# A change to a kernel

A Trainium2 kernel in raw Bass. Each change is traced through the code before it is run; then its result is given, and at the end why.

## The inputs

From the reference program:

~~~python
D_MODEL = 1024
BATCH = 1
SEQ = 256
DEPTH = 2
HEAD_DIM = 64
N_FOX = 6
N_DSA = 5
N_SB = 5
N_IDX_HEADS = 8
IDX_DIM = 64
TOPK_MAX = 256
N_MEM = 256
N_CA_HEADS = 4
CA_HEAD_DIM = 128
D_FF = 2816
ROPE_THETA = 10000.0
Q_BLOCK = 128
NORM_EPS = 1e-6
N_BRANCH = 3
HALF_STEP = 0.5
FGATE_BIAS_OFFSET = 3.0
FOX_W = N_FOX * HEAD_DIM
DSA_W = N_DSA * HEAD_DIM
SB_W = N_SB * HEAD_DIM
CA_W = N_CA_HEADS * CA_HEAD_DIM
IN_SPLITS = (3 * FOX_W, N_FOX, 3 * DSA_W, N_IDX_HEADS * IDX_DIM, IDX_DIM, N_IDX_HEADS, 3 * SB_W, N_BRANCH * D_MODEL)
D_IN = 3 * FOX_W + N_FOX + 3 * DSA_W + N_IDX_HEADS * IDX_DIM + IDX_DIM + N_IDX_HEADS + 3 * SB_W + N_BRANCH * D_MODEL
MIX_WIDTH = D_MODEL
SSD_HEADS = 8
SSD_HEAD_DIM = 64
SSD_INNER = SSD_HEADS * SSD_HEAD_DIM
SSD_GROUPS = 2
SSD_STATE = 128
SSD_CONV = 4
SSD_CHUNK = 256
SSD_XBC = SSD_INNER + 2 * SSD_GROUPS * SSD_STATE
SC_HEADS = 4
SC_HEAD_DIM = 64
SC_WIDTH = SC_HEADS * SC_HEAD_DIM
SC_CONV = 3
NSA_HEADS = 4
NSA_HEAD_DIM = 64
def setup_inputs(seed=0):
    out = dict(first_inputs(seed))
    for name, value in second_inputs(seed + 1).items():
        if name != "x":
            out[name + "_2"] = value
    return out
def setup_inputs(seed=0):
    import zlib
    import numpy as np
    out = dict(_drawn_inputs(seed))
    spreads = {}
    factors = {'ca_norm': 6.855,
     'mem_norm': 6.093,
     'ssd_d_2': 5.052,
     'ssd_norm_w_2': 3.205,
     'cmp_k_pos_2': 64.0,
     'cmp_v_pos_2': 28.475,
     'ffn_norm_w_2': 3.147,
     'ffn_conv_b_2': 3.199,
     'final_norm_w_2': 8.691,
     'ffn2_norm': 3.374}
    for name, (base, spread) in spreads.items():
        noise = np.random.default_rng([zlib.crc32(name.encode()), seed]).standard_normal(out[name].shape)
        drawn = base * np.exp(spread * noise) if base else spread * noise
        out[name] = jnp.asarray(drawn.astype(out[name].dtype))
    for name, factor in factors.items():
        out[name] = (out[name] * factor).astype(out[name].dtype)
    return out
~~~

## The kernel

This version passes the check below. Parts that the changes do not touch are left out, as marked.

~~~python
import numpy as np
import concourse.bass as bass
from concourse import mybir
import itertools
from contextlib import ExitStack
F32 = mybir.dt.float32
I32 = mybir.dt.int32
ALU = mybir.AluOpType
ACT = mybir.ActivationFunctionType
AX = mybir.AxisListType
P = 128
D = 1024
S = 256
# ... lines 14 to 17 left out
N_FOX, N_DSA, N_SB, N_IDX = 6, 5, 5, 8
FOX_W, DSA_W, SB_W = N_FOX * HD, N_DSA * HD, N_SB * HD
CA_H, CA_W = 4, 512
# ... lines 21 to 28 left out
TRI = S + P
# ... lines 30 to 39 left out
SSD_H, SSD_W = 8, 512
# ... lines 41 to 47 left out
NSA_H = 4
# ... lines 49 to 97 left out
class Banks:
    def __init__(self, n, where):
        self.n, self.where, self.queue = n, where, [(b, None) for b in range(4)]
    def count(self, entries):
        for i in range(entries):
            b, last = self.queue[i]
            if isinstance(last, str):
# ... lines 105 to 111 stand in the diff
    def take(self, kind, releaser="dve_released"):
        b, _ = self.queue.pop(0)
        self.queue.append((b, releaser))
        self.where.setdefault(kind, []).append(b)
        return b
    def widen(self):
        self.queue[:0] = [(b, None) for b in range(4, 8)]
    def narrow(self):
        self.count(len(self.queue))
# ... lines 121 to 124 left out
        self.queue = [(b, r) for b, r in self.queue if b < 4]
# ... lines 126 to 128 left out
        self.queue = [(b, None) for b, _ in self.queue]
    def released(self, name="dve_released"):
        return self.n.value(name) + sum(r == name for _, r in self.queue)
def build(nc, io, out, plan, found):
# ... lines 133 to 135 left out
    with ctx:
        ctx.enter_context(nc.allow_non_contiguous_dma(reason="a few broadcast vectors"))
        def sb(name, shape, dt=F32):
            return ctx.enter_context(nc.sbuf_tensor(name, shape, dt))
# ... lines 140 to 152 left out
        gains = sb("gains", [P, 96])
        vecs2 = sb("vecs2", [P, DEPTH, 274])
        rows1 = sb("rows1", [P, P])
# ... lines 156 to 163 left out
        bank = [ctx.enter_context(nc.psum_tensor(f"bank{i}", [P, 512], F32)) for i in range(8)]
# ... lines 165 to 167 left out
        ident = K("ident")
# ... lines 169 to 197 left out
        nsc, npT = cw(T, 2 * NSA_H, S), cw(2 * NSA_H, TRI)
# ... lines 199 to 219 left out
        mT, cbT, xdt, zE = cg(SSD_H, TRI), cg(2, TRI), cg(T, SSD_W), cg(4, S)
# ... lines 221 to 248 left out
        sem = {name: ctx.enter_context(nc.semaphore(name)) for name in (
            [f"weights_in{r}" for r in range(RING)]
            + ["ident_in", "x_in0", "x_in1", "consts_in",
               "gains_in", "rows1_in", "rows2_in", "bcast_in",
               "positions_in", "mem_in",
               "down_used",
# ... lines 255 to 289 left out
        def seen(engine, kind):
            i = seen_at.get((engine, kind), 0)
            seen_at[engine, kind] = i + 1
            return bank[where[kind][i]]
# ... lines 294 to 311 left out
        SLOTS2C = [X2[2:4], X2[4:6], X2[6:8]]
# ... lines 313 to 315 left out
        EARLY = 4
# ... lines 317 to 328 stand in the diff
            return gains[:, 16 * i + 8 * l + c:16 * i + 8 * l + c + 1]
# ... lines 330 to 333 left out
        def tile_parts(tiles):
            parts = []
            for j, (_, _, cols) in enumerate(tiles):
# ... lines 337 to 359 left out
        class Loader:
# ... lines 361 to 375 left out
            def down(self, w, l, rows, order=None):
                slots = -(-rows // (2 * P))
                tail = slots - tail_of(slots)
                for k in range(slots):
                    r = self.slot(("down_used", 1) if k < tail else ("acc_done", 4 if k == tail else 0))
                    v = ring[r][:, :].rearrange("p (c n) -> p c n", n=D)
                    first = P * order[2 * k] if order else 2 * P * k
# ... lines 383 to 390 left out
            def first(self, w_gu, between):
                r = self.slot(("up_done", 2))
                v = ring[r][:, :].rearrange("p (c n) -> p c n", n=S)
                for half, done in enumerate(("first_in", f"weights_in{r}")):
                    for a, o in ((0, 0), (P, D_FF)):
                        self.sp.dma_start(v[:, 4 * half:4 * half + 4, a:a + P],
                                          w_gu[0, 512 * half:512 * half + 512, o:o + P]
                                          .rearrange("(c p) n -> p c n", p=P)).then_inc(sem[done], 16)
                    if half == 0:
                        between()
            def ffn_s(self, w_gu, w_down, l, between=None, early=EARLY_S):
                for f in range(early - EARLY_S if between else 0, N_F):
                    self.cols(w_gu, l, [(0, f * P, P), (P, f * P + D_FF, P)],
                              ("up_done", 2) if f < early else ("product_done", 7))
                    if between and f == RING - 1:
# ... lines 406 to 412 stand in the diff
                self.down_s(w_down, l, PASS2, ALONE)
# ... lines 414 to 503 left out
        class Slots:
            def __init__(self, n):
                self.n, self.g = n, 0
            def next(self, loads):
                r = self.g % RING
                self.g += 1
                name = f"weights_in{r}"
                self.r, self.loaded = r, (name, self.n(name, 16 * loads))
                return ring[r][:, :], (sem[name], self.loaded[1])
# ... lines 513 to 517 left out
        def _(pe):
            n = Counts()
            banks = Banks(n, where)
            slots = Slots(n)
            def free(kind, releaser="dve_released"):
                last = banks.oldest()
                if last:
                    pe.wait_ge(sem[last[0]], last[1])
                return bank[banks.take(kind, releaser)]
# ... lines 527 to 544 left out
            def norm_step(tile):
                two = two_norms[0]
                sums_at, factors_at = (0.5 if late[0] else 0), (1.5 if two else 1)
                if x_turned[0]:
                    sums_at, factors_at = 1, 1.5
                if tile == sums_at:
                    if x_turned[0]:
                        pe.wait_ge(sem["x_kept"], 4)
                    pe.wait_ge(sem["sums_ready"], n("sums_ready"))
                    for src, a in ((hT, 0), (a4, T)) if two else ((hT, 0),):
# ... lines 555 to 560 stand in the diff
                        n("rstd_done", 2)
                        pe.wait_ge(sem["rstd2_done"], n("rstd2_done"))
                    else:
                        pe.wait_ge(sem["rstd_done"], n("rstd_done"))
                    for src, a in ((rstd, 0), (rstd2, S)) if two else ((rstd, 0),):
                        for t in range(T):
                            mm = pe.matmul(bank[5][:, a + t * P:a + (t + 1) * P], src[:, t:t + 1].to_broadcast([P, P]),
                                           ident, start=True, stop=True)
                    mm.then_inc(sem["rstd_spread"], 1)
                    two_norms[0] = late[0] = x_turned[0] = False
            x_turned = [True]
# ... lines 572 to 575 left out
            class Down:
# ... lines 577 to 586 left out
                def load(self, s):
                    view, loaded = slots.next(2 if self.rows(2 * s + 1) < P else 1)
                    pe.wait_ge(*loaded)
# ... lines 590 to 610 left out
            def down(src, chunks, ready, last_rows=P):
                d = Down(src, range(chunks), last_rows)
                n_slots = -(-chunks // 2)
                first = 2 * (n_slots - tail_of(n_slots))
# ... lines 615 to 618 left out
            def proj(tiles_all):
                for i, tiles in enumerate(pairs(tiles_all)):
                    view, loaded = slots.next(len(tile_parts(tiles)))
                    view = view.rearrange("p (c n) -> p c n", n=S)
                    pe.wait_ge(*loaded)
# ... lines 624 to 630 left out
                            .then_inc(sem["proj_done"], 1)
                        norm_step(k)
            def tokens(loads, width, src, kind="proj_done", releaser="dve_released"):
                view, loaded = slots.next(loads)
                view = view.rearrange("p (c n) -> p c n", n=S)
                pe.wait_ge(*loaded)
                for t in range(T):
                    b = free(kind, releaser)
                    tok(b, t, view, width, src).then_inc(sem[kind], 1)
            def gate_tiles(count):
                for _ in range(count // 2):
                    view, loaded = slots.next(1)
                    view = view.rearrange("p (c n) -> p c n", n=S)
                    pe.wait_ge(*loaded)
# ... lines 645 to 682 left out
            def first_tiles(view, loaded):
# ... lines 684 to 695 left out
                pe.wait_ge(*loaded)
# ... lines 697 to 700 left out
                        if c == 6:
                            mm.then_inc(sem["up_done"], 1)
# ... lines 703 to 709 stand in the diff
                    if f == 0 and x_turned[0]:
                        first_tiles(view, loaded)
                        continue
                    pe.wait_ge(*loaded)
                    for half in range(2):
                        b = free("up_done")
                        up(b, view, half * P, P, xg, first=(f == 0 and half == 0), tile=2 * f + half)\
# ... lines 717 to 722 stand in the diff
                    i = len(sum_slots)
                    s1, s2, s3, s4 = sums_of(i, P, 4)
                    ra, rb, rc = (bank[k][:, 0:P] for k in SETS[f % 2])
                    b11, b12, b21, b22 = hT[:, 0:4, 0:P], hT[:, 0:4, P:S], hT[:, 4:8, 0:P], hT[:, 4:8, P:S]
                    t1, t2, t3, t4 = (Th[:, k, :, :] for k in range(4))
                    pe.wait_ge(sem["sums_made"], i + 1)
                    if f > early:
                        pe.wait_ge(sem["gu_ready"], gu0 + f - 1)
# ... lines 731 to 737 stand in the diff
                        between(f)
                down_s(PASS, lambda: pe.wait_ge(sem["gu_ready"], gu0 + N_F - 1))
                banks.all_free()
# ... lines 741 to 748 stand in the diff
                        mm = pe.matmul(out_, a[:, c, :], b_[:, c, :], start=(start and c == 0), stop=(c == 3),
                                       skip_group_check=True)
                    mm.then_inc(sem["product_done"], 1)
# ... lines 752 to 757 stand in the diff
                    for half in range(2 if f < 21 else 1):
                        b = free("up_done")
                        up(b, view, half * P, P, xg, first=(p == 0 and half == 0)).then_inc(sem["up_done"], 1)
# ... lines 761 to 767 stand in the diff
                    ra, rb, rc = (bank[k][:, 0:P] for k in SETS[1 - q % 2])
                    b11, b12, b21, b22 = hT[:, 0:4, 0:P], hT[:, 0:4, P:S], hT[:, 4:8, 0:P], hT[:, 4:8, P:S]
                    t1, t2, t3, t4 = (Th[:, k, :, :] for k in range(4))
                    pe.wait_ge(sem["sums_made"], i + 1)
                    if q == 1:
                        pe.wait_ge(sem["dve_released"], banks.released())
                    if q >= 2:
                        pe.wait_ge(sem["gate_ready"], gate0 + EARLY2 + q - 1)
                        pe.wait_ge(sem["snapped"], snap0 + 5 * (q - 1))
# ... lines 777 to 781 left out
                def read(tiles):
                    pe.wait_ge(sem["gate_ready"], gate0 + len(ORDER2) - tiles)
                    pe.wait_ge(sem["snapped"], snap0 + 5 * (last_ - tiles))
                down_s(PASS2, lambda: read(1), lambda: read(0), lambda: pe.wait_ge(sem["gu_ready"], gu0 + len(ORDER2)),
# ... lines 786 to 791 left out
            def down_s(passes, first_banks, second_banks=None, all_gu=None, alone=()):
                tg0, pairs_ = n.value("tg_ready"), passes[-1][-1] + 1
                for half in range(2):
# ... lines 795 to 798 left out
                    for js in passes:
                        view, _ = slots.next(2 + 2 * len(alone) if js == passes[-1] else 2)
                        a11, a12, a21, a22 = blocks_down(slots.r, len(js))
# ... lines 802 to 807 left out
                        def product(name, where_, part, k):
                            j = js[k]
                            moving = dict(P1=guT[:, 2 * j, 0:P], P2=guT[:, 2 * j + 1, 0:P], P3=guT[:, 2 * j + 1, P:S],
                                          P4=Tg[:, j, 3, :], P5=Tg[:, j, 0, :], P6=Tg[:, j, 1, :], P7=Tg[:, j, 2, :])[name]
                            for m in range(2):
                                mm = pe.matmul(bank[4 * half + where_][:, S * part + P * m:S * part + P * (m + 1)],
                                               stat[name][:, k, P * m:P * (m + 1)], moving,
                                               start=(j == 0 and part == 0 and m == 0), stop=(j == pairs_ - 1),
                                               skip_group_check=True)
                            return mm
# ... lines 818 to 858 left out
                            last[i].then_inc(sem["attn_done"], 1)
# ... lines 860 to 877 left out
                pe.matmul(b[:, S + 8:S + 16], incl, lf[:, 1, :], start=False, stop=True).then_inc(sem["attn_done"], 1)
            def spread_row(out_, h, p0, rows_, w, start, stop):
                return pe.matmul(out_, ident[p0:p0 + rows_, p0 + h:p0 + h + 1].to_broadcast([rows_, P]),
                                 lf_sums[p0:p0 + rows_, 0:w], start=start, stop=stop, skip_group_check=True)
            def attention1():
                pe.wait_ge(sem["dve_released"], banks.released() - T)
# ... lines 884 to 896 left out
                      .then_inc(sem["attn_done"], 1)
# ... lines 898 to 905 left out
                        .then_inc(sem["attn_done"], 1)
# ... lines 907 to 926 left out
                    pe.wait_ge(sem["act_released"], kept + 2 * i + 2)
# ... lines 928 to 931 left out
                        .then_inc(sem["attn_done"], 1)
# ... lines 933 to 943 left out
                    pe.wait_ge(sem["act_released"], kept + min(2 * i + 2, N_DSA))
# ... lines 945 to 948 left out
                        .then_inc(sem["attn_done"], 1)
                outputs_kept = banks.released()
                wide = banks.narrow()
                for m in range(C):
                    if m % 2 == 0:
                        view, loaded = slots.next(10)
                        view = view.rearrange("p (m k n) -> p m k n", m=2, k=C)
                        pe.wait_ge(*loaded)
# ... lines 957 to 960 left out
                    mm.then_inc(sem["proj_done"], 1)
                    if m == 0:
                        pe.wait_ge(sem["dve_released"], outputs_kept)
# ... lines 964 to 971 left out
                          .then_inc(sem["proj_done"], 1)
# ... lines 973 to 975 left out
            def memory():
                pe.wait_ge(sem["memg_ready"], n("memg_ready"))
                for j in range(2):
                    view, loaded = slots.next(1)
                    view = view.rearrange("p (c n) -> p c n", n=S)
                    pe.wait_ge(*loaded)
                    for i in range(2):
                        b = free("proj_done")
                        up(b, view, i * P, P, memG).then_inc(sem["proj_done"], 1)
# ... lines 985 to 987 left out
                for j in range(2):
                    view, loaded = slots.next(1)
                    view = view.rearrange("p (c n) -> p c n", n=S)
                    pe.wait_ge(*loaded)
                    for i in range(2):
                        b = free("proj_done")
                        up(b, view, i * P, P, hT).then_inc(sem["proj_done"], 1)
                queries = banks.released()
                for i in range(2):
                    pe.wait_ge(sem["dve_released"], queries - 2 + 2 * i)
# ... lines 998 to 1003 left out
                        mm.then_inc(sem["attn_done"], 1)
# ... lines 1005 to 1014 left out
                kept = banks.released("act_released") - CA_H
                for h in range(CA_H):
                    pe.wait_ge(sem["act_released"], kept + h + 1)
                    b = free("attn_done")
# ... lines 1019 to 1021 left out
                    mm.then_inc(sem["attn_done"], 1)
# ... lines 1023 to 1035 stand in the diff
                            b = free(kind, releaser)
                            up(b, view, j * P, P, xg if early else hT, first=(name == "sc" and i == 0),
                               tile=i if early else None)\
                                .then_inc(sem[kind], 1)
                            if early:
                                norm_step(i)
                def pair_heads(products):
                    bs = [free("attn_done") for _ in range(2)]
# ... lines 1044 to 1047 left out
                                mm.then_inc(sem["attn_done"], 1)
# ... lines 1049 to 1060 left out
                pe.wait_ge(sem["dve_released"], banks.released() - 2)
# ... lines 1062 to 1071 left out
                for half in range(2):
                    view, loaded = slots.next(2)
                    view = view.rearrange("p (j n) -> p j n", n=P)
                    pe.wait_ge(*loaded)
# ... lines 1076 to 1084 left out
                tiles_of(SLOTS2C[0:1])
                pe.wait_ge(sem["cmp_kept"], n("cmp_kept"))
                b = free("attn_done")
                pe.matmul(b[:, 0:32], cmpG, K("fold"), start=True, stop=True).then_inc(sem["attn_done"], 1)
                decay_sums()
                tiles_of(SLOTS2C[1:2])
                pe.wait_ge(sem["operand_ready"], n("operand_ready"))
                b = free("attn_done")
# ... lines 1093 to 1102 stand in the diff
                    for h in range(NSA_H):
                        a = (t * 2 + h // 2) * 16
# ... lines 1105 to 1107 left out
                            mm.then_inc(sem["attn_done"], 1)
                tiles_of(SLOTS2Z[0:1], "gate_done", "act_released")
# ... lines 1110 to 1114 left out
                    mm.then_inc(sem["attn_done"], 1)
# ... lines 1116 to 1120 left out
                      .then_inc(sem["attn_done"], 1)
# ... lines 1122 to 1127 left out
                                   for h in (2 * i, 2 * i + 1)]).then_inc(sem["attn_done"], 1)
                out_ = Down(yT, OUT2)
# ... lines 1130 to 1141 left out
                pe.wait_ge(sem["act_released"], banks.released("act_released"))
# ... lines 1143 to 1148 left out
                        .then_inc(sem["attn_done"], 1)
# ... lines 1150 to 1155 left out
                mm.then_inc(sem["attn_done"], 1)
# ... lines 1157 to 1163 left out
                mm.then_inc(sem["attn_done"], 1)
                out_.chunk(3)
                scaled = n.value("operand_ready")
                out_.tail(4, lambda k: (sem["operand_ready"], scaled + k - 3))
                n("operand_ready", 4)
            layer = [0]
            def keep_busy(products_):
                for _ in range(products_):
                    pe.matmul(bank[7][:, 0:S], b4[:, 0, 0:P], b4[:, 0, :], start=True, stop=True)
            def x_turn(half):
                pe.wait_ge(sem[f"x_in{half}"], 16)
                for k in (2 * half, 2 * half + 1):
                    for m in (2 * k, 2 * k + 1):
                        for t in range(T):
                            mm = pe.transpose(acc(m)[:, t * P:(t + 1) * P], x_in[:, t, m * P:(m + 1) * P], ident)
# ... lines 1179 to 1181 left out
            keep_busy(5)
            pe.wait_ge(sem["ident_in"], 16)
            pe.wait_ge(sem["gains_in"], 16)
# ... lines 1185 to 1194 stand in the diff
                if l == 0:
                    pe.wait_ge(sem["consts_in"], 16)
# ... lines 1197 to 1214 left out
                mm.then_inc(sem["attn_done"], 1)
# ... lines 1216 to 1240 left out
        def _(act):
# ... lines 1242 to 1256 left out
                       .then_inc(sem["act_released"], 1)
            def exps(*parts):
                act.wait_ge(sem["exp_in"], n("exp_in"))
                for v in parts:
                    ins = act.activation(v, v, ACT.Exp)
                ins.then_inc(sem["exp_out"], 1)
            def exps_less_max(p, t, heads, w):
                act.wait_ge(sem["exp_in"], n("exp_in"))
                for h in range(heads):
                    ins = act.activation(p[:, t, h, 0:w], p[:, t, h, 0:w], ACT.Exp, bias=neg_max[:, t, h:h + 1],
                                         accum_out=exp_sum[:, t, h:h + 1])
                ins.then_inc(sem["exp_out"], 1)
            def sigmoids(*parts):
                act.wait_ge(sem["sigmoid_in"], n("sigmoid_in"))
# ... lines 1271 to 1279 left out
                        act.wait_ge(sem["proj_done"], done)
# ... lines 1281 to 1289 left out
                n("proj_done", tiles)
                for _ in range(tiles):
                    seen("act", "proj_done")
            def not_kept(banks_):
                n("attn_done", banks_)
                for _ in range(banks_):
                    seen("act", "attn_done")
# ... lines 1297 to 1309 left out
                       .then_inc(sem["act_released"], 1)
            def ffn_s(between=None, early=EARLY_S):
# ... lines 1312 to 1320 left out
                for f in range(early, N_F):
# ... lines 1322 to 1324 left out
                    for k, (product, src) in enumerate(((1, ra), (2, rc), (3, ra), (5, ra))):
                        if k == 3:
                            silu(f - 1)
                        act.wait_ge(sem["product_done"], p0 + product)
# ... lines 1329 to 1333 left out
            def ffn2_s(l):
# ... lines 1335 to 1365 left out
                for p in range(EARLY2, len(ORDER2) + 1):
# ... lines 1367 to 1370 left out
                    def snap(k, product, src):
                        if p < len(ORDER2):
                            act.wait_ge(sem["product_done"], p0 + product)
# ... lines 1374 to 1388 left out
                    if p < len(ORDER2):
                        act.wait_ge(sem["product_done"], p0 + 7)
                        act.activation(b4[:, p % 4, 0:P], ra, ACT.Copy).then_inc(sem["snapped"], 1)
# ... lines 1392 to 1444 left out
            for l in range(DEPTH):
# ... lines 1446 to 1459 left out
                exps(zS[:, :, :])
                gate_tiles(6, 6)
                for t in range(T):
                    exps_less_max(sc, t, N_FOX, P * (t + 1))
                gate_tiles(12, 6)
                turned(pT, range(N_FOX), TRI)
                not_kept((DSA_BANKS + CA_BANKS if l else 2) + SB_BANKS + FOX_BANKS + IDX_BANKS)
                for i in range(N_FOX // 2):
                    act.wait_ge(sem["attn_done"], n("attn_done"))
                    act.activation(oT[:, i, :], seen("act", "attn_done")[:, 0:S], ACT.Copy)\
                       .then_inc(sem["act_released"], 1)
                gate_tiles(18, 2)
                for t in range(T):
                    exps_less_max(sc, t, N_DSA, P * (t + 1))
# ... lines 1474 to 1488 left out
                                       ACT.Copy).then_inc(sem["act_released"], 1)
# ... lines 1490 to 1493 left out
            for l in range(DEPTH):
# ... lines 1495 to 1501 left out
                exps(anegs[:, :])
                exps_less_max(nsc, 0, 2 * NSA_H, P)
                act.wait_ge(sem["cmp_done"], n("cmp_done", 2))
# ... lines 1505 to 1516 stand in the diff
                    b = seen("act", "gate_done")
                    act.activation(zE[:, i, :], b[:, 0:S], ACT.Silu).then_inc(sem["act_released"], 1)
                turned(npT, range(2 * NSA_H), TRI)
# ... lines 1520 to 1523 left out
                       .then_inc(sem["act_released"], 1)
# ... lines 1525 to 1527 left out
            tiles = where["attn_done"]
            act.wait_ge(sem["rstd_done"], 2 + 7 * DEPTH)
            for half in range(2):
                act.wait_ge(sem["attn_done"], len(tiles) - 2 + 2 * half)
# ... lines 1532 to 1537 left out
        def _(pool):
# ... lines 1539 to 1552 left out
            def turned_sum(j):
                b11, b12, b21, b22 = guT[:, 2 * j, 0:P], guT[:, 2 * j, P:S], guT[:, 2 * j + 1, 0:P], guT[:, 2 * j + 1, P:S]
                t1, t2, t3, t4 = (Tg[:, j, k, :] for k in range(4))
# ... lines 1556 to 1560 left out
                pool.tensor_tensor(t4, b21, t2, ALU.subtract).then_inc(sem["tg_ready"], 1)
# ... lines 1562 to 1577 left out
            def ffn2_s(l):
                gu0, snap0 = n.value("gu_ready"), n.value("snapped")
# ... lines 1580 to 1589 left out
                for p in range(EARLY2, len(ORDER2)):
                    q = p - EARLY2
                    pool.wait_ge(sem["snapped"], snap0 + 5 * q + 4)
# ... lines 1593 to 1614 left out
        def _(v):
# ... lines 1616 to 1669 left out
            def row_means():
                v.wait_ge(sem["mean_summed"], n("mean_summed"))
                ts(ms[:, :], bank[4][:, 0:T], 1.0 / D, EPS, ALU.mult, ALU.add).then_inc(sem["ms_done"], 1)
            def row_factors(between=None):
                row_means()
                if between:
                    between()
                v.wait_ge(sem["rstd_spread"], n("rstd_spread"))
                v.tensor_copy(rbc[:, :], bank[5][:, 0:S])
                v.drain()
# ... lines 1680 to 1742 left out
            def make_sums():
                i = made[0]
                made[0] += 1
                loaded, _, (r, js) = sum_slots[i]
                if i >= 3:
                    v.wait_ge(sem[sum_slots[i - 3][1][0]], sum_slots[i - 3][1][1])
                v.wait_ge(sem[loaded[0]], loaded[1])
                a11, a12, a21, a22 = blocks_up(r) if js is None else blocks_down(r, js)
                s1, s2, s3, s4 = sums_of(i, P, 4) if js is None else sums_of(i, S, js)
                tt(s1, a21, a22, ALU.add)
                tt(s3, a11, a21, ALU.subtract)
                v.drain()
                tt(s2, s1, a11, ALU.subtract)
                v.drain()
                tt(s4, a12, s2, ALU.subtract).then_inc(sem["sums_made"], 1)
            def turn_h():
                for k in range(2):
                    tt(hT[:, 4 * k:4 * k + 4, :], xg[:, 4 * k:4 * k + 4, :], spread(4), ALU.mult)
                v.drain()
                b11, b12, b21, b22 = hT[:, 0:4, 0:P], hT[:, 0:4, P:S], hT[:, 4:8, 0:P], hT[:, 4:8, P:S]
                t1, t2, t3, t4 = (Th[:, k, :, :] for k in range(4))
                tt(t1, b12, b11, ALU.subtract)
                tt(t3, b22, b12, ALU.subtract)
                v.drain()
# ... lines 1767 to 1772 stand in the diff
                    v.wait_ge(sem["up_done"], n("up_done"))
                    tt(a4[:, j, :], seen("dve", "up_done")[:, 0:S], rbc[:, :], ALU.mult)\
                        .then_inc(sem["dve_released"], 1)
                    v.drain().then_inc(sem["gate_ready"], 1)
                    v.wait_ge(sem["up_done"], n("up_done"))
                    tt(b4[:, j, :], seen("dve", "up_done")[:, 0:S], rbc[:, :], ALU.mult)\
                        .then_inc(sem["dve_released"], 1)
                def early(f):
                    j = f % 4
                    v.wait_ge(sem["gate_sigmoid"], n("gate_sigmoid"))
# ... lines 1783 to 1789 stand in the diff
                    early(0)
                    early_read(1)
                    early(1)
                    early_read(2)
                    make_sums()
# ... lines 1795 to 1806 stand in the diff
                    keep = snaps[f % 2]
# ... lines 1808 to 1813 left out
                    make_sums()
# ... lines 1815 to 1820 left out
                    tt(guT[:, f, 0:P], e4[:, j, 0:P], ra, ALU.mult).then_inc(sem["gu_ready"], 1)
# ... lines 1822 to 1825 left out
            def boundary_s(kind, gained, scale, rope=False, alone=False, last_products=None):
# ... lines 1827 to 1836 left out
                def half(p):
                    def product(where_, part):
                        return bank[4 * p + where_][:, S * part:S * (part + 1)].rearrange("p (m s) -> p m s", s=P)
# ... lines 1840 to 1866 left out
                    if alone:
                        stt(x22, product(3, 1), scale, x22, ALU.mult, ALU.add).then_inc(sem["x_ready"], 1)
# ... lines 1869 to 1900 left out
            def ffn2_s(l):
# ... lines 1902 to 1904 left out
                        .then_inc(sem["dve_released"], 1)
# ... lines 1906 to 1909 left out
                            .then_inc(sem["dve_released"], 1)
# ... lines 1911 to 1917 left out
                def product(p):
                    f = ORDER2[p]
                    w = min(P, D_FF2 - f * P)
                    v.wait_ge(sem["silu_done"], n("silu_done"))
                    if w == P:
                        v.wait_ge(sem["up_convolved"], n("up_convolved"))
                        up_ = ups[:, p % 4, :]
                    else:
                        v.wait_ge(sem["up_moved"], n("up_moved"))
                        up_ = b4[0:w, p % 4, :]
                    tt(guT[0:w, f, :], a4[0:w, p % 4, :], up_, ALU.mult).then_inc(sem["gu_ready"], 1)
# ... lines 1929 to 1938 left out
                for p in range(EARLY2, len(ORDER2)):
                    j, q = p % 4, p - EARLY2
                    _, rb, rc = (bank[k][:, 0:P] for k in SETS[1 - q % 2])
# ... lines 1942 to 1944 left out
                    v.wait_ge(sem["product_done"], p0 + 4)
# ... lines 1946 to 1953 stand in the diff
                def last_products():
                    for p in (2, 1):
                        product(len(ORDER2) - p)
# ... lines 1957 to 1960 left out
                tt(a4[0:w, 0, :], b[0:w, 0:S], rope[0:w, blk, 0, :], ALU.mult).then_inc(sem["dve_released"], 1)
# ... lines 1962 to 1969 left out
                    v.wait_ge(sem["proj_done"], n("proj_done"))
# ... lines 1971 to 1995 left out
                    v.wait_ge(sem["attn_done"], n("attn_done"))
# ... lines 1997 to 1999 left out
                    v.tensor_copy(d[p0:p1, :], b[p0:p1, 0:S]).then_inc(sem["dve_released"], 1)
# ... lines 2001 to 2008 left out
                 .then_inc(sem["dve_released"], 1)
# ... lines 2010 to 2016 left out
                ins.then_inc(sem["dve_released"], 1)
# ... lines 2018 to 2022 left out
                        v.wait_ge(sem["proj_done"], n("proj_done"))
# ... lines 2024 to 2028 left out
                        ins.then_inc(sem["dve_released"], 1)
                v.drain()
                for h in range(N_SB):
                    v.wait_ge(sem["attn_done"], n("attn_done"))
# ... lines 2033 to 2055 left out
                    v.wait_ge(sem["attn_done"], n("attn_done"))
                    tt(zS[:, h, :], seen("dve", "attn_done")[:, 0:TRI], lbS[:, h, :], ALU.add)\
                        .then_inc(sem["dve_released"], 1)
                v.drain().then_inc(sem["exp_in"], 1)
                v.wait_ge(sem["attn_done"], n("attn_done"))
# ... lines 2061 to 2067 left out
                        v.wait_ge(sem["attn_done"], n("attn_done"))
# ... lines 2069 to 2072 left out
                        ins.then_inc(sem["dve_released"], 1)
# ... lines 2074 to 2078 left out
                        v.wait_ge(sem["attn_done"], n("attn_done"))
# ... lines 2080 to 2082 left out
                            .then_inc(sem["dve_released"], 1)
# ... lines 2084 to 2115 left out
                        v.wait_ge(sem["attn_done"], n("attn_done"))
# ... lines 2117 to 2120 left out
                            .then_inc(sem["dve_released"], 1)
# ... lines 2122 to 2132 left out
                v.wait_ge(sem["act_released"], n("act_released", 24 + N_FOX + 3))
# ... lines 2134 to 2137 left out
                        v.wait_ge(sem["proj_done"], n("proj_done"))
                        tt(a4[:, k, :], gates[:, C * k + m, :], seen("dve", "proj_done")[:, 0:S], ALU.mult)\
                            .then_inc(sem["dve_released"], 1)
# ... lines 2141 to 2148 left out
                    v.wait_ge(sem["proj_done"], n("proj_done"))
                    v.tensor_copy(ckT[:, h, :], seen("dve", "proj_done")[:, 0:S]).then_inc(sem["dve_released"], 1)
                for h in range(CA_H):
                    v.wait_ge(sem["proj_done"], n("proj_done"))
# ... lines 2153 to 2155 left out
                        v.wait_ge(sem["attn_done"], n("attn_done"))
                        ts(csc[:, t, 2 * i:2 * i + 2, :], seen("dve", "attn_done")[:, :].rearrange("p (h k) -> p h k", h=2),
                           P ** -0.5, None, ALU.mult).then_inc(sem["dve_released"], 1)
# ... lines 2159 to 2169 left out
            def mixer2(l):
# ... lines 2171 to 2196 left out
                    ins.then_inc(sem["dve_released"], 1)
                def tiles_of(slots_):
                    for name, i, _ in itertools.chain(*slots_):
                        v.wait_ge(sem["proj_done"], n("proj_done"))
                        place(name, i, seen("dve", "proj_done"))
# ... lines 2202 to 2209 left out
                    v.wait_ge(sem["proj_done"], n("proj_done"))
# ... lines 2211 to 2216 left out
                v.drain().then_inc(sem["sigmoid_in"], 1)
# ... lines 2218 to 2232 left out
                            v.wait_ge(sem["attn_done"], n("attn_done"))
# ... lines 2234 to 2236 left out
                                .then_inc(sem["dve_released"], 1)
# ... lines 2238 to 2257 left out
                v.wait_ge(sem["attn_done"], n("attn_done"))
                b = seen("dve", "attn_done")
                v.tensor_copy(hid[:, :, :], b[:, 0:32].rearrange("p (i n) -> p i n", n=16)).then_inc(sem["dve_released"], 1)
# ... lines 2261 to 2266 left out
                tt(e_, e_, h_, ALU.mult).then_inc(sem["sigmoid_in"], 1)
# ... lines 2268 to 2270 left out
                tiles_of([SLOTS2C[1][0:1]])
                v.wait_ge(sem["sigmoid_out"], n("sigmoid_out", 2))
                tt(h_, h_, e_, ALU.mult).then_inc(sem["operand_ready"], 1)
                tiles_of([SLOTS2C[1][1:2]])
                v.drain().then_inc(sem["sigmoid_in"], 1)
                v.wait_ge(sem["attn_done"], n("attn_done"))
                b = seen("dve", "attn_done")
# ... lines 2278 to 2292 stand in the diff
                    for t in range(T):
# ... lines 2294 to 2304 left out
                for t in range(T):
                    v.wait_ge(sem["attn_done"], n("attn_done"))
                    tt(xdt[:, t, :].rearrange("p (h d) -> p h d", d=HD),
                       seen("dve", "attn_done")[:, :].rearrange("p (h d) -> p h d", d=HD),
                       lfn[:, t, :].unsqueeze(2).to_broadcast([P, SSD_H, HD]), ALU.mult).then_inc(sem["dve_released"], 1)
# ... lines 2310 to 2374 left out
            v.wait_ge(sem["attn_done"], n("attn_done"))
# ... lines 2376 to 2384 stand in the diff
                if l == 0:
# ... lines 2386 to 2438 left out
~~~

## The check

Each version is built for the chip and then run in the instruction-level simulator with its race detector on. The run must end, and the outputs must be finite and agree with the reference within bounds. A version can fail by a data race, a semaphore race, a deadlock, NaN or inf, wrong values, a read of memory that it has not written, or a refusal by the build. The simulator fills memory that was never written with NaN and refuses most reads of bytes that still belong to an earlier tile. The race detector takes semaphore waits and drains, with what follows from them, as order. Queue order serves between TensorE's matmuls and transposes, except in the row-tile case below; on another engine it does not order a compute instruction's write after an earlier compute instruction's read, whatever the distance. It also counts as data races, when nothing orders them, two engines on one PSUM bank and 32-partition quadrant, reads included; two matmuls from different row tiles of one tiling mode into one bank and quadrant; and two Pool instructions in which different Q7 cores both read or both write the same 16 partitions, the cores being counted from each operand's start partition. A wait on an engine's compute instruction covers its earlier compute instructions. Most reads of SBUF or PSUM bytes last written under another tensor's name are refused, padding included.

## Change 1, to the kernel above

~~~diff
--- before.py
+++ after.py
@@ -105,7 +105,7 @@
                 self.queue[i] = (b, (last, self.n(last)))
     def first(self, these):
         self.count(len(self.queue))
-        self.queue.sort(key=lambda entry: entry[0] not in these)
+        self.queue.sort(key=lambda entry: these.index(entry[0]) if entry[0] in these else len(these))
     def oldest(self):
         self.count(1)
         return self.queue[0][1]
@@ -317,12 +317,13 @@
         EARLY_S = 2
         EARLY_FIRST = 3
         N_F = D_FF // P
-        SETS = ((4, 2, 3), (5, 6, 7))
+        SETS = ((4, 3, 2), (5, 6, 7))
         PASS = ((0,), (1, 2), (3, 4), (5, 6), (7, 8), (9, 10))
         PASS2 = ((0,), (1, 2), (3, 4), (5, 6), (7, 8), (9,))
         ALONE = ((20, P), (21, D_FF2 % P))
         ORDER2 = (0, 1, 21) + tuple(range(2, 21))
         EARLY2 = 3
+        LOADS2 = (0, 1, 3, 2) + tuple(range(4, 22))
         DOWN_P = (("P1", 0, 0), ("P6", 0, 1), ("P7", 1, 0), ("P4", 1, 1), ("P5", 2, 0), ("P3", 2, 1), ("P2", 3, 0))
         def gain(name, l, c=0):
             i = ("ffn1", "mix", "ca", "mem", "ffn2").index(name)
@@ -406,7 +407,8 @@
                         between()
                 self.down_s(w_down, l, PASS)
             def ffn2_s(self, w_gu, w_down, l):
-                for p, f in enumerate(ORDER2):
+                for p in LOADS2:
+                    f = ORDER2[p]
                     w = min(P, D_FF2 - f * P)
                     self.cols(w_gu, l, [(0, f * P, w), (w, f * P + D_FF2, w)],
                               ("product_done", 7) if p >= EARLY2 else ("up_done", 2 if w == P else 1))
@@ -555,6 +557,9 @@
                         for t in range(T):
                             mm = pe.matmul(bank[4][:, a + t:a + t + 1], src[:, 0, t * P:(t + 1) * P], ones[:, 0:1],
                                            start=True, stop=True)
+                    if x_turned[0]:
+                        pe.wait_ge(sem["rows1_in"], 16 * 6)
+                        mm = pe.transpose(bank[4][:, S:S + P], rows1[:, :], ident)
                     mm.then_inc(sem["mean_summed"], 1)
                 elif tile == factors_at:
                     if two:
@@ -703,7 +708,7 @@
                 norm_step(1)
             def ffn_s(between=None, early=EARLY_S):
                 gu0 = n.value("gu_ready")
-                banks.first(SETS[0][1:])
+                banks.first((2, 3))
                 for f in range(early):
                     view, loaded = slots.next(2)
                     view = view.rearrange("p (c n) -> p c n", n=S)
@@ -717,6 +722,10 @@
                             .then_inc(sem["up_done"], 1)
                         norm_step(2 * f + half)
                 pe.wait_ge(sem["t_ready"], n("t_ready"))
+                tiles_read = banks.released()
+                def first_read(i):
+                    if i in (1, 5):
+                        pe.wait_ge(sem["dve_released"], tiles_read - 2 * EARLY_S + (1 if i == 1 else 2))
                 for f in range(early, N_F):
                     slots.next(2)
                     a11, a12, a21, a22 = blocks_up(slots.r)
@@ -731,7 +740,7 @@
                     snap0 = n.value("snapped")
                     products(((a11, b11, ra, 0, True), (s1, t1, rc, 0, True), (s2, t2, ra, 1, False),
                               (s4, b22, rc, 2, False), (s3, t3, ra, 3, False), (a12, b21, rb, 0, True),
-                              (a22, t4, ra, 4, False)), snap0)
+                              (a22, t4, ra, 4, False)), snap0, first_read if f == early == EARLY_S else None)
                     n("snapped", 4)
                     sum_slots.append((slots.loaded, ("product_done", n("product_done", 7)), (slots.r, None)))
                     if between:
@@ -741,8 +750,10 @@
                 n("gate_ready", N_F)
                 n("gu_ready", gu0 + N_F - n.value("gu_ready"))
                 chunk_order[0] = (4, 5, 0, 1, 6, 7, 2, 3)
-            def products(seven, snap0):
-                for a, b_, out_, snap, start in seven:
+            def products(seven, snap0, bank_read=None):
+                for i, (a, b_, out_, snap, start) in enumerate(seven):
+                    if bank_read:
+                        bank_read(i)
                     if snap:
                         pe.wait_ge(sem["snapped"], snap0 + snap)
                     for c in range(4):
@@ -752,6 +763,9 @@
             def ffn2_s():
                 gu0, gate0, snap0 = n.value("gu_ready"), n.value("gate_ready"), n.value("snapped")
                 for p, f in enumerate(ORDER2[:EARLY2]):
+                    if p == EARLY2 - 1:
+                        slots.next(2)
+                        first_slot = (slots.r, slots.loaded)
                     view, loaded = slots.next(2)
                     view = view.rearrange("p (c n) -> p c n", n=S)
                     pe.wait_ge(*loaded)
@@ -761,7 +775,10 @@
                         norm_step(2 * p + half)
                 pe.wait_ge(sem["t_ready"], n("t_ready"))
                 for q in range(len(ORDER2) - EARLY2):
-                    slots.next(2)
+                    if q == 0:
+                        slots.r, slots.loaded = first_slot
+                    else:
+                        slots.next(2)
                     a11, a12, a21, a22 = blocks_up(slots.r)
                     i = len(sum_slots)
                     s1, s2, s3, s4 = sums_of(i, P, 4)
@@ -1023,13 +1040,15 @@
                 weighed = banks.released() - CA_H
                 down(coT, CA_H, lambda k: (sem["dve_released"], weighed + k + 1))
             def mixer2():
-                def tiles_of(slots_, kind="proj_done", releaser="dve_released"):
+                def tiles_of(slots_, kind="proj_done", releaser="dve_released", between=None):
                     for tiles in slots_:
                         view, loaded = slots.next(len(tile_parts(tiles)))
                         view = view.rearrange("p (c n) -> p c n", n=S)
                         pe.wait_ge(*loaded)
                         for j, (name, i, _) in enumerate(tiles):
                             early = name == "sc" and i < 4
+                            if j == 1 and between:
+                                between()
                             if name == "kv":
                                 h_known()
                                 banks.widen()
@@ -1093,10 +1112,12 @@
                 pe.matmul(b[:, 0:N_CMP], w2s[:, layer[0], 0:P], hid[:, 0, 0:N_CMP], start=True, stop=True)
                 pe.matmul(b[0:N_CMP, 16:16 + HD], hid[:, 1, 0:N_CMP], w2s[:, layer[0], P:P + HD],
                           start=True, stop=True).then_inc(sem["attn_done"], 1)
-                for h in range(SSD_H):
-                    b = free("attn_done")
-                    spread_row(b[:, 0:S], h, 32 * (h % 4), 32, S, True, True).then_inc(sem["attn_done"], 1)
-                tiles_of(SLOTS2C[2:3])
+                def spread_sums(heads):
+                    for h in heads:
+                        b = free("attn_done")
+                        spread_row(b[:, 0:S], h, 32 * (h % 4), 32, S, True, True).then_inc(sem["attn_done"], 1)
+                spread_sums(range(4))
+                tiles_of(SLOTS2C[2:3], between=lambda: spread_sums(range(4, SSD_H)))
                 pe.wait_ge(sem["dve_released"], banks.released() - 2)
                 bs = [free("attn_done") for _ in range(2)]
                 for t in range(T):
@@ -1185,10 +1206,7 @@
             b = free("attn_done")
             pe.transpose(b[:, 0:16], rows1[0:16, :], ident[0:16, 0:16]).then_inc(sem["attn_done"], 1)
             x_turn(0)
-            pe.wait_ge(sem["rows1_in"], 16 * 6)
-            b = free("attn_done")
-            pe.transpose(b[:, 0:P], rows1[:, :], ident).then_inc(sem["attn_done"], 1)
-            keep_busy(3)
+            keep_busy(2)
             for l in range(DEPTH):
                 late[0] = l > 0
                 ffn_s(None if l else mem_turn, EARLY_S if l else EARLY_FIRST)
@@ -1505,12 +1523,12 @@
                 act.activation(cmpG, seen("act", "cmp_tile")[:, 0:P], ACT.Copy).then_inc(sem["act_released"], 1)
                 act.drain().then_inc(sem["cmp_kept"], 1)
                 sigmoids((hidE[:, :, :], 2.0 * float(np.sqrt(2.0 / np.pi))))
-                exps(mT[:, :, :])
                 for a, b in ((0, 6), (6, 8)):
                     act.wait_ge(sem["sigmoid_in"], n("sigmoid_in"))
                     act.activation(xbc[:, a:b, :], xbc[:, a:b, :], ACT.Silu).then_inc(sem["sigmoid_out"], 1)
                     if a == 0:
-                        exps_less_max(nsc, 1, 2 * NSA_H, S)
+                        exps(mT[:, :, :])
+                exps_less_max(nsc, 1, 2 * NSA_H, S)
                 exps(cmpS[:, :, :, 0:N_CMP])
                 for i in range(4):
                     act.wait_ge(sem["gate_done"], n("gate_done"))
@@ -1767,6 +1785,8 @@
                 tt(t2, b22, t1, ALU.subtract)
                 v.drain()
                 tt(t4, b21, t2, ALU.subtract).then_inc(sem["t_ready"], 1)
+            def last_gains():
+                v.tensor_copy(gains[:, 16:96], bank[4][:, S + 16:S + 96])
             def ffn_s(between=None, early_=EARLY_S):
                 def early_read(f):
                     j = f % 4
@@ -1783,7 +1803,7 @@
                     v.drain()
                     tt(guT[:, f, :], e4[:, j, :], b4[:, j, :], ALU.mult).then_inc(sem["gu_ready"], 1)
                 if early_ > EARLY_S:
-                    row_factors()
+                    row_factors(last_gains)
                     early_read(0)
                     turn_h()
                     make_sums()
@@ -1795,12 +1815,12 @@
                     early(2)
                 else:
                     row_factors(make_sums)
+                    turn_h()
                     early_read(0)
-                    turn_h()
+                    early_read(1)
+                    make_sums()
                     early(0)
-                    early_read(1)
                     early(1)
-                    make_sums()
                 for f in range(early_, N_F):
                     j = f % 4
                     ra, rb, rc = (bank[k][:, 0:P] for k in SETS[f % 2])
@@ -1946,8 +1966,12 @@
                     tt(a4[:, j, P:S], keep[:, 2, :], rc, ALU.add)
                     v.wait_ge(sem["product_done"], p0 + 6)
                     tt(a4[:, j, 0:P], keep[:, 0, :], rb, ALU.add).then_inc(sem["gate_ready"], 1)
-                    product(p - 2)
-                    make_sums()
+                    if p < len(ORDER2) - 1:
+                        product(p - 2)
+                        make_sums()
+                    else:
+                        make_sums()
+                        product(p - 2)
                     conv(p)
                     n("product_done", 7)
                     n("snapped", 5)
@@ -2278,15 +2302,17 @@
                 v.tensor_copy(kcT[:, 0:N_CMP], b[:, 0:N_CMP])
                 v.tensor_copy(vcs[0:N_CMP, :], b[0:N_CMP, 16:16 + HD]).then_inc(sem["dve_released"], 1)
                 for h in range(SSD_H):
+                    if h == 4:
+                        tiles_of([SLOTS2C[2][0:1]])
                     v.wait_ge(sem["attn_done"], n("attn_done"))
                     b = seen("dve", "attn_done")
                     stt(mT[:, h, 0:S], b[:, 0:S], cq[:, 0, h:h + 1], K("causal_t", 0, S), ALU.subtract, ALU.add)
                     stt(mT[:, h, S:TRI], b[:, P:S], cq[:, 1, h:h + 1], K("causal_t", S, TRI), ALU.subtract, ALU.add)\
                         .then_inc(sem["dve_released"], 1)
                 v.drain().then_inc(sem["exp_in"], 1)
+                tiles_of([SLOTS2C[2][1:2]])
+                v.drain().then_inc(sem["sigmoid_in"], 1)
                 less_max(nsc[:, 1, :, :], 1, 8, S)
-                tiles_of(SLOTS2C[2:3])
-                v.drain().then_inc(sem["sigmoid_in"], 1)
                 for g in sharing(NSA_H):
                     v.wait_ge(sem["attn_done"], n("attn_done"))
                     b = seen("dve", "attn_done")[:, 0:NSA_H * 16].rearrange("p (t h n) -> p t h n", t=T, h=2)
@@ -2376,9 +2402,6 @@
             v.tensor_copy(gains[:, 0:16], seen("dve", "attn_done")[:, 0:16]).then_inc(sem["dve_released"], 1)
             v.drain()
             boundary("turned", lambda c: gain("ffn1", 0, c))
-            v.wait_ge(sem["attn_done"], n("attn_done"))
-            v.tensor_copy(gains[:, 16:96], seen("dve", "attn_done")[:, 16:96]).then_inc(sem["dve_released"], 1)
-            v.drain()
             for l in range(DEPTH):
                 ffn_s(None if l else mem_work, EARLY_S if l else EARLY_FIRST)
                 boundary_s("add", lambda c: gain("mix", l, c), 0.5, rope=(l == 0))
~~~

### Trace

1. The hunks, in order.
- `Banks.first` now sorts by position in `these`.
- `SETS[0]` becomes (4, 3, 2). `LOADS2` swaps the loads of positions 2 and 3 of `ORDER2`.
- `norm_step` transposes `rows1` into bank 4, columns 256:384, before `mean_summed`.
- PE `ffn_s` uses `banks.first((2, 3))` and adds `first_read` waits on `dve_released`.
- `products` takes a callback. PE `ffn2_s` reserves the slot of q=0 ahead of p=2.
- `tiles_of` takes `between`; `spread_sums` is split 4 and 4 around a tile of `SLOTS2C[2]`.
- The PE preamble loses one `free("attn_done")`, its transpose and its increment of `attn_done`; `keep_busy` goes from 3 to 2.
- Act reorders the `mT` exp, Silu and `exps_less_max` of mixer 2.
- Vector adds `last_gains`, reorders the early work of `ffn_s`, the last `product`/`make_sums` of `ffn2_s`, and the `mT`/tiles/`less_max` part of mixer 2. It drops one `attn_done` wait and `seen`.

2. Banks of SETS[0]. Do products overwrite early tiles still unread? The first four tiles with `EARLY_S` = 2 take banks 2, 3, then the other two. With (4, 3, 2), product 0 goes to bank 4, product 1 (i=1) to bank 2, product 5 to bank 3. `first_read(1)` waits for `tiles_read - 4 + 1`, the first tile's release (bank 2); `first_read(5)` for `tiles_read - 4 + 2`, bank 3. The tiles are released in order by Vector's a4/b4 reads. At i=3 and i=4 the target is bank 4, and at i=2 bank 4 too; i=3 writes rc, bank 2, already freed. The other SETS banks (5, 6, 7) are outside the ring. This closes.

3. Vector order in `ffn_s`. `turn_h` now precedes `early_read(0)`; PE waits for `t_ready` and then, through `first_read`, for the two reads. `early_read(1)` needs `up_done` 3 and 4, issued before PE's `t_ready` wait. `make_sums` precedes `early(0)`; it needs a loaded ring slot only. No cycle shows in the printed lines.

4. `LOADS2` and the slots. PE takes slots in the order p=0, p=1, q=0's (p=3), p=2, then p=4. The loader's order is 0, 1, 3, 2, 4. They match. `sum_slots` gains its q=0 entry with `first_slot`, both the index r and the load value. Both loads count 2 DMAs each (slots.next(2)), so each count is 32. The releases `("product_done", 7)` and `("up_done", 2 or 1)` are registered in the changed load order; the slot reuse lines are left out.

5. The last product of `ffn2_s`. `make_sums` before `product(p - 2)` at p=21: it waits on a load and on the release of sum entry i-3, both independent of that product. It closes.

6. Rows transposed in bank 4. Is bank 4 free? PE waits `x_kept` 4 before the sums, so the turned x has been read. The transpose follows finished one-shot sums at columns 0:2, whose data stay; the Trainium skill says a clear touches bits, not data. Vector reads 272:352 after `mean_summed`, and the `v.drain()` inside `row_factors` follows it. The next product into bank 4 is f=4 (f=3 uses SETS[1]), after `t_ready`, which Vector raises later than `last_gains`. The rows wait `16 * 6` moved with the transpose. This closes.

7. Mixer 2. PE issues spreads 0..3, tile 0 of the slot, spreads 4..7, tile 1. Vector takes heads 0..3, tile 0, heads 4..7, then tile 1: the same. Act takes sigmoid, Silu a=0 (sigmoid_in from the previous tile pair), `mT` exp, Silu a=6, then nsc. Vector's order of raises is exp_in (mT), sigmoid_in, less_max for nsc. They match.

8. The removed preamble tile. Which readers count `attn_done`? Vector's wait and `seen("dve", ...)` for it went together with PE's `free` and increment. The Act queue keeps its own count: `not_kept((DSA_BANKS + CA_BANKS if l else 2) + SB_BANKS + FOX_BANKS + IDX_BANKS)`, where `not_kept` does `n("attn_done", banks_)` and advances `seen("act", "attn_done")` that many times. What is the 2 at l=0? For l=1 the term names the tiles that followed Act's fox reads in layer 0. For l=0 it must stand for what precedes mixer 1: the old preamble raised `attn_done` twice (rows 0:16, then all rows). `x_turn`'s printed lines use no such tile. `mem_turn` is left out, but no printed raise lies between. The old total is thus exactly 2 and the new total is 1. The diff does not touch this line.

9. Follow it. Let K = SB_BANKS + FOX_BANKS + IDX_BANKS. The fox outputs are now tiles number K+2, K+3, K+4 of `attn_done` (indices K+1..K+3 from zero). Act skips K+2 entries, so its three reads are indices K+2, K+3, K+4, behind waits for K+3, K+4, K+5. Thus `oT[:, 0]` gets the second output, `oT[:, 1]` the third, and `oT[:, 2]` comes from the next `attn_done` tile, which belongs to the DSA work that Vector reads through `seen("dve", "attn_done")`. Before the change the indices were K+2..K+4 for the outputs themselves, so the constant agreed then.

10. How does the third read meet the machine? Act waits for K+5 of `attn_done`, and Vector waits for the same value for its own read of that bank. Neither waits for the other: Act raises `act_released`, Vector raises `dve_released`. Two engines reading one PSUM bank and quadrant with nothing between them is a conflict; the Trainium skill's PSUM page counts reads against reads. Further, PE records the bank's releaser as Vector.

11. Could it hang first? PE would need the third `act_released` before issuing tile K+5. The printed waits 926 and 943 concern `kept`, the turned probabilities, and the ring has been widened (`banks.narrow()` comes after), so the fox output banks are likely the newest in the queue. The lines at 933 to 943 are left out, so a stall is possible but not shown. Layer 1's skip uses relative counts and keeps the shift.

12. Weighing. Bank 4, the slots and the reordered streams close. The count of 2 in Act's `not_kept` no longer matches the one remaining preamble tile. The forecast is an unordered Act read of a bank that Vector reads at the same time, detected in layer 0; wrong fox outputs would follow at the end, and a hang is the smaller alternative.

Verdict before the run: it fails with a data race (chance of passing: 5 in 100).

### Result

The version failed with a data race.

~~~text
PsumBankConflict: PSUM bank conflict (core 0): Activation READ(bank2) and the earlier DVE READ(bank2) both use PSUM bank 2, partitions 0-31, and nothing orders them: the earlier instruction is DVE instruction #465 and engine Activation is only synchronized with DVE instructions through #428.
Prior Instruction I-15122 : DVE TensorScalarPtr wait:S[attn_done]>=35 out=[dt.float32@work_set:[[7680, 128], [512, 2], [1, 128]]] in=[dt.float32@bank2_set:[[512, 128], [256, 2], [1, 128]], 0.125, dt.float32@dmask_set:[[512, 128], [0, 2], [1, 128]]] op0=AluOpType.mult reverse0=False op1=AluOpType.add reverse1=False apply_transpose=False is_tensor_scalar_addr=False is_scalar_tensor_tensor=True is_tensor_tensor_scan=False negate_second_output=False  update:S[dve_released]++1
Current Instruction I-11340 : ACT Activation wait:S[attn_done]>=35 out=[dt.float32@arena_set+8476:[[11100, 128], [1, 256]]] in=[dt.float32@bank2_set:[[512, 128], [1, 256]], 0, 1, 0] func=ActivationFunctionType.Copy  update:S[act_released]++1
~~~

## Trying a fix

Step 8 found this fault: the skip of 2 at layer 0 counts a removed preamble tile. The message shows Activation waiting for attn_done>=35 and copying bank2 to the arena, while DVE's own scaled read of bank2, instruction #465, waits for the same 35; Activation is synchronized with DVE only through #428. The skip must become 1.

~~~diff
--- before.py
+++ after.py
@@ -1482,5 +1482,5 @@
                 gate_tiles(12, 6)
                 turned(pT, range(N_FOX), TRI)
-                not_kept((DSA_BANKS + CA_BANKS if l else 2) + SB_BANKS + FOX_BANKS + IDX_BANKS)
+                not_kept((DSA_BANKS + CA_BANKS if l else 1) + SB_BANKS + FOX_BANKS + IDX_BANKS)
                 for i in range(N_FOX // 2):
                     act.wait_ge(sem["attn_done"], n("attn_done"))
~~~

With one preamble tile skipped, the three fox reads of Activation meet their own outputs again, and every later count on that queue, the final len(tiles) wait included, moves back with them. The slot order, bank 4 and the mixer 2 streams closed in the trace. The remaining risk is a second fault behind the first, in left-out lines that count attn_done or in the reordered reads, since the run stopped in layer 0. Chance of passing: 77 in 100.

The patched version passed the check.

The run confirms the count of 1 in the simulator; the patched version was not run on a chip. The patch cures the fault, adds no wait and gives up no part of the change; no other constant skip of `attn_done` tiles is printed. The forecast's "the final len(tiles) wait included" is false: `tiles = where["attn_done"]` is TensorE's record, so that wait does not depend on ScalarE's skip. The reorderings passed together; none is proven alone.

## Why change 1 failed

The deciding rule stands in the Trainium skill's PSUM page and in the check: two engines that access one bank and quadrant with nothing between them can collide, and the check counts this as a race, reads against reads included. Before the change ScalarE's skip equalled the number of tiles ahead of its fox outputs, so it did not read the tile that VectorE reads in the message. After the change the skip is one too large, and no semaphore stands between the two reads. A chip would be harmed too: overlapping reads can raise `PSUM_COLLISION` and return wrong data, and even without overlap `oT` holds the wrong tiles (not run).

The trace in hindsight. Steps 8 to 10 decided it.

Step 2 is false where it says "at i=3 and i=4 the target is bank 4". With `SETS[0]` = (4, 3, 2), i=3 is `(s4, b22, rc, 2, False)`, so bank 2; only i=0, 2, 4 and 6 use `ra`, bank 4. The same step then states bank 2 for i=3, and its conclusion stands.

Step 3 is false where it says that `make_sums` "needs a loaded ring slot only". From the fourth sum on (`if i >= 3`) it also waits for the release of entry i-3 of `sum_slots`, and the reordered branch runs past that point. That entry belongs to earlier products, so no cycle follows from it. Step 11 also names its two waits one line too early: they stand at lines 927 and 944.

Step 8 assumed that `mem_turn` and the other left-out lines raise nothing more; the pass with a count of 1 supports that. Step 11 guessed at left-out lines about a stall; no run reported one. The patched version keeps the slot, bank 4 and mixer 2 reorderings.

To carry over. When a change adds a PSUM tile to a shared production sequence or removes one from it, check every engine that counts or skips that sequence, including constant skips such as `not_kept` in streams the change does not touch.
